# A change to a kernel

A Trainium2 kernel in Tile. Each change is traced through the code before it is run; then its result is given, and at the end why.

## The inputs

From the reference program:

~~~python
D_MODEL = 1024
BATCH = 1
SEQ = 128
DEPTH = 1
DEC_BATCH = 1
DEC_SEQ = 512
PAST_LEN = 256
GRID_W = 64
D_MIX = D_MODEL
D_RWKV = D_MIX // 2
HEAD_A = 64
N_HEADS_A = D_RWKV // HEAD_A
D_FNET = D_MIX // 4
N_FNET_GROUPS = 4
FNET_GW = D_FNET // N_FNET_GROUPS
D_POOL = D_MIX - D_RWKV - D_FNET
POOL_WINDOWS = (2, 4, 8, 16)
POOL_GW = D_POOL // len(POOL_WINDOWS)
DECAY_LORA = 64
AAA_LORA = 64
GATE_LORA = 128
N_DIR = 2
D_FF = 4 * D_MODEL
RMS_EPS = 1e-6
GN_EPS = 64e-5
R_OFF = 0
K_OFF = R_OFF + D_RWKV
V_OFF = K_OFF + D_RWKV
WD_OFF = V_OFF + D_RWKV
AD_OFF = WD_OFF + N_DIR * DECAY_LORA
GD_OFF = AD_OFF + N_DIR * AAA_LORA
SHIFT_END = GD_OFF + GATE_LORA
F_OFF = SHIFT_END
P_OFF = F_OFF + D_FNET
D_IN = P_OFF + D_POOL
kernel_name = "hybrid_rwkv7_fnet_pool_prefix_dit_step"
F32 = jnp.float32
_drawn_inputs = setup_inputs
def setup_inputs(seed: int = 0) -> dict:
    key = jax.random.key(seed)
    ks = jax.random.split(key, 32)
    nrm = lambda k, shape, s: jax.random.normal(k, shape, F32) * s
    D = D_MODEL
    return {
        "x_prompt": nrm(ks[0], (BATCH, SEQ, D), 1.0),
        "x_sample": nrm(ks[1], (DEC_BATCH, DEC_SEQ, D), 1.0),
        "state_wkv": nrm(ks[2], (DEC_BATCH, DEPTH, N_DIR, N_HEADS_A, HEAD_A, HEAD_A), 0.5),
        "c": nrm(ks[3], (DEC_BATCH, D), 1.0),
        "c_ctx": nrm(ks[4], (D,), 1.0),
        "w_ada": nrm(ks[5], (DEPTH, D, 6 * D), 0.5 * D ** -0.5),
        "b_ada": nrm(ks[6], (DEPTH, 6 * D), 0.02),
        "norm1_g": 1.0 + nrm(ks[7], (DEPTH, D), 0.05),
        "w_in": nrm(ks[8], (DEPTH, D, D_IN), D ** -0.5),
        "mu_shift": jax.random.uniform(ks[9], (DEPTH, SHIFT_END), F32),
        "w0": jax.random.uniform(ks[10], (DEPTH, N_DIR, D_RWKV), F32, -6.0, -1.0),
        "w_up": nrm(ks[11], (DEPTH, N_DIR, DECAY_LORA, D_RWKV), 0.1 * DECAY_LORA ** -0.5),
        "a0": nrm(ks[12], (DEPTH, N_DIR, D_RWKV), 0.1),
        "a_up": nrm(ks[13], (DEPTH, N_DIR, AAA_LORA, D_RWKV), 0.1 * AAA_LORA ** -0.5),
        "g_up": nrm(ks[14], (DEPTH, GATE_LORA, D_RWKV), GATE_LORA ** -0.5),
        "k_k": 0.85 + nrm(ks[15], (DEPTH, D_RWKV), 0.05),
        "k_a": 1.0 + nrm(ks[16], (DEPTH, D_RWKV), 0.05),
        "r_k": nrm(ks[17], (DEPTH, N_HEADS_A, HEAD_A), 0.1),
        "ln_x_w": 1.0 + nrm(ks[18], (DEPTH, D_RWKV), 0.05),
        "ln_x_b": nrm(ks[19], (DEPTH, D_RWKV), 0.02),
        "w_fnet": nrm(ks[20], (DEPTH, N_FNET_GROUPS, FNET_GW, FNET_GW), FNET_GW ** -0.5),
        "w_pool": nrm(ks[21], (DEPTH, len(POOL_WINDOWS), POOL_GW, POOL_GW), POOL_GW ** -0.5),
        "pool_scale": 1.0 + nrm(ks[22], (DEPTH, D_POOL), 0.05),
        "w_out": nrm(ks[23], (DEPTH, D_MIX, D), D_MIX ** -0.5),
        "norm2_g": 1.0 + nrm(ks[24], (DEPTH, D), 0.05),
        "w_ff1": nrm(ks[25], (DEPTH, D, D_FF), D ** -0.5),
        "w_ff2": nrm(ks[26], (DEPTH, D_FF, D), D_FF ** -0.5),
        "final_norm_g": 1.0 + nrm(ks[27], (D,), 0.05),
    }
def setup_inputs(seed=0):
    import zlib
    import numpy as np
    out = dict(_drawn_inputs(seed))
    spreads = {}
    factors = {'state_wkv': 6.341,
     'w_up': 6.604,
     'ln_x_w': 8.0,
     'ln_x_b': 48.388,
     'pool_scale': 8.0,
     'norm2_g': 4.065}
    for name, (base, spread) in spreads.items():
        noise = np.random.default_rng([zlib.crc32(name.encode()), seed]).standard_normal(out[name].shape)
        drawn = base * np.exp(spread * noise) if base else spread * noise
        out[name] = __import__('jax').numpy.asarray(drawn.astype(out[name].dtype))
    for name, factor in factors.items():
        out[name] = (out[name] * factor).astype(out[name].dtype)
    return out
~~~

## The kernel

This version passes the check below. Parts that the changes do not touch are left out, as marked.

~~~python
import itertools
import math
from contextlib import ExitStack
from types import SimpleNamespace
import numpy as np
import concourse.bass as bass
import concourse.bacc as bacc
import concourse.tile as tile
from concourse import mybir
from concourse.bass_utils import run_bass_kernel_spmd
F32 = mybir.dt.float32
F32R = mybir.dt.float32r
BF16 = mybir.dt.bfloat16
AF = mybir.ActivationFunctionType
ALU = mybir.AluOpType
PSUM = bass.MemoryType.PSUM
P = 128
D = 1024
KB = 8
NP_ = 128
NS = 512
NT = NP_ + NS
HB = NT // 2
C = 64
NCH = NT // C
NJ = 4
DFF = 4096
K_OFF, V_OFF, WD_OFF, AD_OFF, GD_OFF, F_OFF, P_OFF = 512, 1024, 1536, 1664, 1792, 1920, 2176
DECAY = math.exp(-0.5)
F16 = mybir.dt.float16
HR = (slice(0, 64), slice(64, 128))
FB = 0.7
FC = 0.2
ADAR = 4
CAT = 0.0
NRAW = 4
HOLD = (1, 2)
XF1 = 1
ST0 = (0, 0, 1, 2, 2)
MB = 3
# ... lines 41 to 50 left out
DN = 512
AH = 3
SLT = 1000000000
RD = 90.0
NB = 4
EWI = 0
EWO = 0
EPL = 1
EKD = 0
EPT = 0
ETA = 0
M1 = 0
CPV = 1000000000.0
PB = 1
BN = 4000.0
SPB = 2
PRE = 9
PIN = 1
VLO = 20
UG = 6
URG = 0.4
RB = 2
NW = 4
NP = 2
GDP = 5
BL = 4000.0
MR = 0.15
GAP = 50.0
GAP1 = 350.0
DGAP = 150.0
EPS = 30.0
BP = 4000.0
BE = 400.0
GE = 200.0
SCHED = ("BL", "BP", "MR", "GAP", "GAP1", "DGAP", "EPS", "DN", "LA", "UG", "URG", "BE", "GE", "SLT", "NB", "BN", "PB")
STAGES = [{"BL": 500.0, "LA": 2, "BP": 6000.0, "GE": 100.0}, {"BE": 200.0, "MR": 0, "GE": 200.0}, {"BP": 4000.0, "NB": 4, "EPS": 50.0}, {"UG": 4}]
LATS = dict(PP=0.0, PV=197.0, PS=197.0, PG=197.0, VP=110.0, VV=125.0, VS=130.0, VG=155.0, SP=100.0, SV=130.0, SS=60.0, SG=130.0,
            GP=80.0, GV=70.0, GS=70.0, GG=110.0)
SL = 0.5
WB = 3
NPAD = 1
FPO = 3
TA = 4
SR = 0.5
PR = 0.7
LA = 1
LT = 4
PW = 4
DB = 0.0
DC = 0.5
RS = 1024.0
AHEAD = 4
OPQ = 3
FWB = 5
ENGS = (mybir.EngineType.PE, mybir.EngineType.DVE, mybir.EngineType.Activation, mybir.EngineType.Pool)
LEVELS = (1, 2, 4, 8, 16, 32)
GROUPS = (((0, 1), (2, 3, 4, 5), (6, 7, 8, 9)), ((0, 1), (6, 7, 8, 9), (2, 3, 4, 5)))
PV = {}
_n = 0
for _name, _k in (("b_ada", 48), ("norm1_g", 8), ("mu_shift", 15), ("w0", 8), ("a0", 8), ("k_k", 4), ("k_a", 4),
                  ("r_k", 4), ("ln_x_w", 4), ("ln_x_b", 4), ("pool_scale", 2), ("norm2_g", 8)):
    PV[_name] = _n
    _n += _k
NPV = _n
def constants():
# ... lines 116 to 133 left out
    def dft(n, scale):
        a = 2 * np.pi * ((np.arange(n)[:, None] * np.arange(n)[None, :]) % n) / n
        return np.cos(a) * scale, np.sin(a) * scale
# ... lines 137 to 141 left out
    c["dft_c"] = np.tile(np.concatenate([c6, -s6], 1), (2, 1)).astype(f)
    def cnt(n, w):
        t = np.arange(n)
        return (np.clip(t + w - w // 2, 0, n) - np.clip(t - w // 2, 0, n)).astype(f)
# ... lines 146 to 151 left out
def bc(ap, n):
    a = ap.unsqueeze(1)
    return a.broadcast_to([ap.shape[0], n, ap.shape[1]])
class Clock:
    FIXED = dict(V=68.0, S=51.0, G=155.0, P=0.0)
    RATE = dict(V=1.04, S=0.83, G=2.1, P=0.0)
    DMA = 1900.0
    BW = 180.0
    BWL = 260.0
    def __init__(self):
        self.free = dict.fromkeys("PVSGD", 0.0)
        self.done, self.used, self.slots = {}, {}, {}
        self.end = 0.0
        self.was, self.round = (True, P), False
    def cost(self, e, name, out, a, k):
        n = math.prod(out.shape[1:])
        if e == "P":
            if name == "transpose":
                return 109.0 * n / 128
            w, x = a[:2]
            big = x.shape[0] > 64
            if x.dtype == F32R:
                return n / 2.4 + 13.5
            if x.dtype != F32:
                return n / 2.4 + 2.5 if big else 13.5 * n / C
            if out.shape[0] == 32:
                return 32.0 * n / 128 if n < 512 else 430.0
            if out.shape[0] > 64:
                return max(207.0, n / 0.6 + 5.0) if big else 0.8 * n
            if w.tensor.name.startswith("WW"):
                return 34.0 * n / 128
            return (0.79 if big else 0.85) * n
        if k.get("op") == ALU.pow:
            return 190.0 * n
        if e == "S":
            return (145.0 if name == "activation" else 160.0 if out.shape[0] == 64 else 51.0) + 0.83 * n
        if e == "V" and name in ("tensor_scalar", "scalar_tensor_tensor"):
            ptr = any(hasattr(x, "tensor") for x in a[1:3 if name == "tensor_scalar" else 2])
            fast = name == "tensor_scalar" and a[0].space != PSUM
            return (130.0 if ptr else 68.0) + (0.55 if fast else 1.04) * n
        if e == "V" and out.shape[0] == 64:
            return 150.0 + 1.04 * n
        if e == "G" and name != "tensor_tensor":
            return 180.0 + 0.83 * n
        return self.FIXED[e] + self.RATE[e] * n
    def tile(self, x):
        t = x.tensor
        n = t.name
        if n not in self.done:
            self.done[n] = self.used[n] = 0.0, "P"
            m = getattr(t, "tag_meta", None)
            if m is not None:
                q = self.slots.setdefault(t.cap_key, [])
                q.append(n)
                b = t.bufs or m.bufs
                if len(q) > b:
                    self.done[n] = self.used[q[-1 - b]]
        return n
    def mode(self, name, out, a):
        m = (a[1].shape[0] > 64, out.shape[0] if name != "transpose" else P)
        if m != self.was:
            self.free["P"] += 150.0 if self.round else 100.0
        self.was, self.round = m, name != "transpose" and a[1].dtype == F32R
    def note(self, e, name, out, a, k):
        if e == "P":
            self.mode(name, out, a)
        rd = [self.tile(x) for x in list(a) + list(k.values()) if hasattr(x, "tensor")]
        outs = [self.tile(x) for x in (out, k.get("accum_out")) if x is not None]
# ... lines 220 to 240 left out
    def __init__(self, clock, key, eng):
        self.clock, self.key, self.eng = clock, key, eng
    def __getattr__(self, name):
        fn = getattr(self.eng, name)
        key = dict(S="A").get(self.key, "D") if name == "dma_start" else self.key
        def call(out, *a, **k):
            self.clock.note(key, name, out, a, k)
            return fn(out, *a, **k)
        return call
class Task:
    def __init__(self, gen, clock, ready=0.0, **kw):
        self.gen, self.clock, self.ready, self.state = gen, clock, ready, None
        self.__dict__.update(kw)
    def step(self):
        c = self.clock
        c.end = self.ready
        self.state = next(self.gen, "end")
        self.ready = c.end + RD
        if isinstance(self.state, (int, float)):
            self.ready += self.state
        elif hasattr(self.state, "tensor"):
            self.ready = c.done[self.state.tensor.name][0] + RD
        return self.state != "end"
def build(nc, tc, T):
    es = ExitStack()
    DRAM = bass.MemoryType.DRAM
    clock = Clock()
    V = Timed(clock, "V", nc.vector)
    S = Timed(clock, "S", nc.scalar)
    G = Timed(clock, "G", nc.gpsimd)
    PE = Timed(clock, "P", nc.tensor)
    dma = Timed(clock, "D", nc.sync).dma_start
    mm = PE.matmul
    def pin(start):
        prev = {}
        for i in nc.cur_bb.bb.instructions[start:]:
            if i.engine in ENGS:
                if i.engine in prev:
                    tc.add_manual_dep(i, prev[i.engine], mybir.DependencyInfo(mybir.DependencyClass.NoSync, mybir.DependencyReason.DATA),
                                      reason="program order")
                prev[i.engine] = i.name
    cp = es.enter_context(tc.tile_pool(name="cp", bufs=1))
    wp = es.enter_context(tc.tile_pool(name="wp", bufs=WB))
    dp = es.enter_context(tc.tile_pool(name="dp", bufs=1, space=DRAM))
    psb = es.enter_context(tc.tile_pool(name="psb", bufs=8, space=PSUM))
    def pm():
        return psb.tile([P, 512], F32, tag="b", name="pb")
    ident = cp.tile([P, P], F32, name="ident")
    dma(ident[:], T["ident"])
    ccr = wp.tile([P, 4, P], F32, tag="raw", name="ccr", bufs=RB)[0:16, 0, :]
    dma(ccr, T["cc"])
    prr = wp.tile([P, 4, P], F32, tag="raw", name="prr", bufs=RB)[0:NPV, 0, :]
# ... lines 293 to 298 left out
    def order_after(i, before):
        tc.add_manual_dep(i, before.name, mybir.DependencyInfo(mybir.DependencyClass.NoSync, mybir.DependencyReason.DATA), reason="program order")
    def wsplit(src, c0, hf, lo_eng, raw=None, to=None):
        r = raw
        if r is None:
            r = wp.tile([P, 4, P], F32, tag="raw", name="raw", bufs=RB)
            dma(r[:], src[:, 4 * hf:4 * hf + 4, c0:c0 + P])
        hi, lo = to or [wp.tile([P, 4, P], F32R, tag=n, name=n) for n in ("whi", "wlo")]
        split_copy[0] = S.copy(hi[:], r[:]).ins
        lo_eng.tensor_tensor(lo[:], r[:], hi[:].bitcast(F32), op=ALU.subtract)
        return hi, lo
    def gemm_steps(pss, w, a, kb, first, last, extra=0):
# ... lines 311 to 324 left out
    def gemm_kb(*args):
        for _ in gemm_steps(*args):
            pass
    def gemm(src, c0, a, lo_eng, halves=(0, 1), extra=0):
        pss = [pm(), pm()]
        for n, hf in enumerate(halves):
            w = wsplit(src, c0, hf, lo_eng)
            for i in range(4):
                gemm_kb(pss, w, a, 4 * hf + i, n == 0 and i == 0, n == len(halves) - 1 and i == 3, extra)
        return pss
    prm = cp.tile([P, NPV], F32, name="prm")
# ... lines 336 to 340 left out
    cc = cp.tile([P, 16], F32, name="ccol")
    V.tensor_copy(cc[:], ps0[:, 0:16])
    sgm = cp.tile([P, 16], F32, name="sgm")
    S.activation(sgm[:], cc[:], AF.Tanh, scale=0.5)
    V.tensor_scalar(sgm[:], sgm[:], 0.5, 0.5, op0=ALU.mult, op1=ALU.add)
    sil = cp.tile([P, KB, 32], F32, name="sil")
# ... lines 347 to 349 left out
    def pv(name, i=0, n=1):
        o = PV[name] + i
        return prm[:, o:o + n]
    half = cp.tile([P, 16], F32, name="halfm")
    V.memset(half[:], -0.5)
    mod = cp.tile([P, 48, 2], F32, name="mod")
    def ada_steps(ks, nk, queue):
        todo = [(k, h, k2) for k in ks for h in range(2) for k2 in range(KB // nk)]
        for n, (k, h, k2) in enumerate(todo):
# ... lines 359 to 368 left out
            asb = wp.tile([P, 512], F32, tag="raw", name="asb", bufs=RB)
# ... lines 370 to 378 left out
    def ada_quads(ks, slots, ahead):
        todo = [(k, h, cb, k2) for k in ks for h in range(2) for cb in range(4) for k2 in range(2)]
        place = {}
        def load(n):
            if n < len(todo):
                k, h, cb, k2 = todo[n]
                pool, tag, bufs = slots[n % len(slots)]
                place[n] = pool.tile([P, 4, P], F32, tag=tag, name="wa", bufs=bufs)
                c0 = k * D + 512 * h + P * cb
                dma(place[n][:], T["w_ada"][4 * k2 * P:4 * (k2 + 1) * P, c0:c0 + P].rearrange("(a p) n -> p a n", p=P))
        for n in range(ahead):
            load(n)
        for n, (k, h, cb, k2) in enumerate(todo):
# ... lines 392 to 401 left out
            asb = wp.tile([P, 512], F32, tag="raw", name="asb", bufs=RB)
# ... lines 403 to 411 left out
    def ada_load(pool, k, h, k2, tag):
        r = pool.tile([P, 2, 512], F32, tag=tag, name="wa")
        dma(r[:], T["w_ada"][2 * k2 * P:2 * (k2 + 1) * P, k * D + 512 * h:k * D + 512 * h + 512].rearrange("(a p) n -> p a n", p=P))
        return r
    def mcol(k, b, which):
        return mod[:, 8 * k + b, which:which + 1]
    gs1 = cp.tile([P, 8, 2], F32, name="gs1")
    gs2 = cp.tile([P, 8, 2], F32, name="gs2")
    def gscale(dst, k, gname, b0=0, n=8):
        for i in range(2):
            V.scalar_tensor_tensor(dst[:, b0:b0 + n, i], mod[:, 8 * k + b0:8 * k + b0 + n, i], 1.0, pv(gname, b0, n), op0=ALU.add, op1=ALU.mult)
    SEG = ((0, slice(0, NP_)), (1, slice(NP_, NT)))
    HALF = [slice(h * HB, (h + 1) * HB) for h in range(2)]
    PCS = (slice(0, 512), slice(512, NT))
    mcs = ExitStack()
    mc = mcs.enter_context(tc.tile_pool(name="mc", bufs=1))
    def const(name, shape, dt=F32):
        return mc.tile(shape, dt, name=name)
# ... lines 430 to 438 left out
    XR = [[const(f"xr{d}{i}", [P, C]) for i in range(3)] for d in range(2)]
# ... lines 440 to 442 left out
    ap_ = acs.enter_context(tc.tile_pool(name="ap", bufs=1, side="right"))
    hh = ap_.tile([P, KB, NT + 2], F32R, name="hhi")
    hl = ap_.tile([P, KB, NT + 2], F32R, name="hlo")
    act1 = (hh, hl)
    pads = [ap_.tile([P, NT + 4], F32, name=f"pad{i}") for i in range(NPAD)]
# ... lines 448 to 461 left out
    fpd = [dp.tile([P, NT], F32, name=f"fpd{i}") for i in range(4)]
    ycd = [dp.tile([P, NT], F32, name=f"ycd{i}") for i in range(8)]
    ukd = [[dp.tile([P, NT], F32, name=f"ukd{j}{i}") for i in range(3)] for j in range(NJ)]
    npad = [0]
    def evac(pss, pp, o=0, b=None):
        for (to, ps, cs, i) in ((0, 0, slice(0, NP_), 0), (NP_, 0, slice(NP_, HB), 1), (HB, 1, slice(0, HB), 1)):
            to += 0 if o is None else (1 if to == 0 else 3)
            S.activation(pp[:, to:to + cs.stop - cs.start], pss[ps][:, cs], AF.Identity, bias=(bias(pss) if b is None else b)[:, i:i + 1])
    def bias(pss):
        if id(pss) not in biases:
            biases.clear()
            b = mp.tile([P, 2], F32, tag="bi", name="bi", bufs=2)
            S.copy(b[:], pss[1][:, HB:HB + 2])
            biases[id(pss)] = b
        return biases[id(pss)]
    biases = {}
    def shift_a(mi, pp, q, eng):
        eng.tensor_tensor(q[:, 0:NP_], pp[:, 0:NP_], pp[:, 2:NP_ + 2], op=ALU.add)
        eng.tensor_tensor(q[:, NP_:NT], pp[:, NP_ + 2:NT + 2], pp[:, NP_ + 4:NT + 4], op=ALU.add)
        V.tensor_scalar(q[:], q[:], hmu[:, mi:mi + 1], None, op0=ALU.mult)
    def shift_b(mi, pp, q, out):
        om = omu[:, mi:mi + 1]
        V.scalar_tensor_tensor(out[:, 0:NP_], pp[:, 1:1 + NP_], om, q[:, 0:NP_], op0=ALU.mult, op1=ALU.add)
        V.scalar_tensor_tensor(out[:, NP_:NT], pp[:, NP_ + 3:NT + 3], om, q[:, NP_:NT], op0=ALU.mult, op1=ALU.add)
    def proj(pool, pss, mi, out, b=None):
        pp = padded(pool)
        evac(pss, pp, b=b)
        shift_a(mi, pp, out, V)
        shift_b(mi, pp, out, out)
    def padded(pool):
        if not padset:
            for n in range(3):
                pp = pool.tile([P, NT + 4], F32, name=f"pp{n}")
                for z in (0, NP_ + 1, NP_ + 2, NT + 3):
                    G.memset(pp[:, z:z + 1], 0.0)
                padset.append(pp)
        padset.append(padset.pop(0))
        return padset[-1]
    padset = []
    def cp(out, ps):
        n = math.prod(out.shape[1:])
        at = clock.done[ps.tensor.name][0] + 197.0
        v, a = (max(clock.free[e], at) + clock.FIXED[e] + clock.RATE[e] * n for e in "VS")
        if v + CPV < a:
            V.tensor_copy(out, ps)
        else:
            S.copy(out, ps)
    def mm2(lhsT, rhs):
        r = []
        for cs in PCS:
            ps = pm()
            w = cs.stop - cs.start
            mm(ps[:, 0:w], lhsT, rhs[:, cs], start=True, stop=True)
            r.append((cs, ps[:, 0:w]))
        return r
    def fnet(fp):
        dftc = fp.tile([P, P], F32, name="dftc")
        S.dma_start(dftc[:], T["dft_c"])
        dftp = fp.tile([P, 2 * P], F32, name="dftp")
        S.dma_start(dftp[:], T["dft_p"])
        wfn = fp.tile([P, 2, C], F32, name="wfn")
        S.dma_start(wfn[:], T["w_fnet"].rearrange("(b g) c d -> (g c) b d", g=2))
        cw = fp.tile([P, 2, 2, P], F32, name="cw")
        G.memset(cw[:], 0.0)
        yield wfn[:]
        for fb in range(2):
            ps = pm()
            for g in range(2):
                R = HR[g]
# ... lines 531 to 533 left out
            for g in range(2):
                R = HR[g]
                S.copy(cw[R, fb, :, g * C:(g + 1) * C], ps[R, 0:P].rearrange("p (a b) -> p a b", b=C))
        dss = []
        def load(t):
            dss.append(fp.tile([P, 2 * H1], F32, tag="ds", name="ds", bufs=2))
            S.dma_start(dss[-1][:], T["dft_s"][t * P:(t + 1) * P, :])
# ... lines 541 to 543 left out
        for fb in range(2):
            f = fp.tile([P, NT], F32, tag="f", name="f", bufs=2)
            S.dma_start(f[:], fpd[fb][:])
            yield f[:]
            gt = fp.tile([P, 5, 2, P], F32, tag="gt", name="gt")
# ... lines 549 to 553 left out
            y = fp.tile([P, NT], F32, tag="yf", name="yf")
# ... lines 555 to 568 left out
            sn = fp.tile([P, H1], F32, tag="sn", name="sn")
# ... lines 570 to 575 left out
    def pool_mix(fp):
        wpl = fp.tile([P, 2, P], F32, name="wpl")
# ... lines 578 to 581 left out
        for pb in range(2):
            x = fp.tile([P, NT], F32, name=f"px{pb}")
            S.dma_start(x[:], fpd[2 + pb][:])
            rc = fp.tile([P, NT], F32, name=f"rc{pb}")
# ... lines 586 to 588 left out
        for pb in range(2):
# ... lines 590 to 594 left out
            def doubling(shape, n, src, sl, tag):
                def new():
                    return fp.tile(shape, F32, tag=tag, name=tag, bufs=2)
# ... lines 598 to 613 left out
            dd = fp.tile([P, NT], F32, tag="dd", name="dd")
# ... lines 615 to 617 left out
            for g in range(2):
                R = HR[g]
# ... lines 620 to 631 left out
    mp = mcs.enter_context(tc.tile_pool(name="mp", bufs=1))
    def tmp(tag, w=NT, bufs=1):
        return mp.tile([P, NT], F32, tag=tag, name=tag, bufs=bufs)[:, 0:w]
    KRV = ((K_OFF, 4), (0, 0), (V_OFF, 8))
    def rsq_bcast(sq, op0, s1, op1, s2):
# ... lines 637 to 640 left out
        st = mp.tile([P, 20], F32, tag="st", name="st", bufs=2)
# ... lines 642 to 644 left out
        A = tmp("sq")
# ... lines 646 to 655 left out
    def first():
        with tc.tile_pool(name="pq", bufs=1) as pq:
            c = {n: mp.tile([P, NT], F32, tag="u" + n, name=n, bufs=2) for n in "krv"}
# ... lines 659 to 662 left out
            def wload(b, hf):
                ws[b, hf] = wp.tile([P, 4, P], F32, tag="raw", name="raw", bufs=RB) if b >= NRAW else pq.tile([P, 4, P], F32, name=f"w{b}{hf}") if b < 3 else w3[:, hf]
                c0 = early[b][0]
                if c0 == AD_OFF:
                    for q in range(2):
                        dma(ws[b, hf][:, :, HR[q]], w_in[:, 4 * hf:4 * hf + 4, c0 + C * (1 - q):c0 + C * (2 - q)])
                else:
                    dma(ws[b, hf][:], w_in[:, 4 * hf:4 * hf + 4, c0:c0 + P])
            def load(n=4):
                for _ in range(n):
                    wa.append(ada_load(pq, *todo.pop(0), atags.pop(0)))
            if XF1:
                for t in range(5):
                    xt.append(pq.tile([P, D], F32, name=f"x{t}", tag=f"x{t}"))
                    dma(xt[t][:], xin[t])
                load()
            else:
                load()
                for t in range(5):
                    xt.append(pq.tile([P, D], F32, name=f"x{t}", tag=f"x{t}"))
# ... lines 683 to 690 left out
            if NRAW > 3:
                w3 = pq.tile([P, 2, 4, P], F32, tag="x0", name="w3")
# ... lines 693 to 697 left out
            def section(n):
                for _ in range(n):
                    next(ada, None)
            ada = itertools.chain(ada, itertools.repeat("end"))
            bsteps = (x for f in (0,) for x in biasing())
            def mids(*plan):
                for n in plan:
                    yield from range(n % 100)
                    if n >= 100:
                        next(b, None)
                    elif next(ada, None) == "end":
                        next(bsteps, None)
                    yield
            xT = pq.tile([P, KB, NT], F32, name="xT")
            def norm(t):
                st = pq.tile([P, 2], F32, tag="st", name="st", bufs=3)
                S.activation(hh[:, 0:2, 0:512] if t % 2 else hh[:, 2:4, 0:512], xt[t][:].rearrange("p (a b) -> p a b", a=2), AF.Square, accum_out=st[:, 0:1])
                V.tensor_scalar(st[:, 0:1], st[:, 0:1], 1.0 / D, 1e-6, op0=ALU.mult, op1=ALU.add)
                G.tensor_tensor(st[:, 1:2], st[:, 0:1], half[:, 0:1], op=ALU.pow)
                return st
            def scale(t, st):
                V.tensor_scalar(xt[t][:], xt[t][:], st[:, 1:2], None, op0=ALU.mult)
            def turn(t):
                pss = []
                for q in range(2):
                    ps = pm()
                    for i in range(4):
                        kb = 4 * q + i
                        PE.transpose(ps[:, i * P:(i + 1) * P], xt[t][:, kb * P:(kb + 1) * P], ident[:])
                    pss.append(ps)
                for q in range(2):
                    (V.tensor_copy if q else S.copy)(xT[:, 4 * q:4 * q + 4, t * P:(t + 1) * P], pss[q][:].rearrange("p (a b) -> p a b", a=4))
            def hsplit(ks):
                for kb in ks:
                    for i, cs in SEG:
                        S.activation(hh[:, kb, cs], xT[:, kb, cs], AF.Identity, scale=gs1[:, kb, i:i + 1])
                        V.scalar_tensor_tensor(hl[:, kb, cs], xT[:, kb, cs], gs1[:, kb, i:i + 1], hh[:, kb, cs].bitcast(F32),
                                               op0=ALU.mult, op1=ALU.subtract)
            def shifts():
                S.copy(hh[:, :, NT:NT + 2], mod[:, 0:8, :])
                V.tensor_tensor(hl[:, :, NT:NT + 2], mod[:, 0:8, :], hh[:, :, NT:NT + 2].bitcast(F32), op=ALU.subtract)
            late_b, pps, behind = [], {}, []
            shp = pq.tile([P, KB, 32], F32, name="shp")
            G.memset(shp[:], 0.0)
            def biasing():
# ... lines 743 to 752 left out
                asb = wp.tile([P, 512], F32, tag="raw", name="asb", bufs=RB)
# ... lines 754 to 758 left out
                bi = pq.tile([P, NRAW, 2], F32, name="bia")
# ... lines 760 to 779 left out
            def wide(b, hf, eng=G):
                split[b, hf] = wsplit(None, 0, 0, eng, ws[b, hf])
# ... lines 782 to 855 left out
    def begin(j, c=None):
# ... lines 857 to 859 left out
        for i, n in enumerate("krv" if not given else ""):
            c[n] = mp.tile([P, NT], F32, tag="u" + n, name=n, bufs=2)
            S.dma_start(c[n][:], ukd[j][i][:])
        for d in range(2):
            s = mp.tile([P, C], F32, tag="s0", name="s0", bufs=4)
# ... lines 865 to 872 left out
        nkk = mp.tile([P, NT], F32, tag="nkk", name="nkk", bufs=2)
# ... lines 874 to 878 left out
        c["kds"] = mp.tile([P, NT], F32, tag="kds", name="kds", bufs=2)
        c["y"] = mp.tile([P, NT], F32, tag="y", name="y", bufs=2)
        vt = mp.tile([P, 5, 2, C], F32, tag="vt", name="vt", bufs=2)
# ... lines 882 to 896 left out
    def task(gen, ready=None, **kw):
        return Task(gen, clock, clock.end if ready is None else ready, **kw)
    def step(q):
        t = q[0]
        if not t.step():
            q.remove(t)
            if q and q is not gemms:
                q[0].ready = max(q[0].ready, t.ready)
    tail = [None]
    lm2 = lmask[:].rearrange("p a b c -> p (a b c)")
    def in_rest():
# ... lines 908 to 911 left out
        def load():
            if loads:
                c0, hf = loads.pop(0)
                return wsplit(w_in, c0, hf, G if EWI else V)
        w = load()
        for j, i, off, mi in blocks:
# ... lines 918 to 931 left out
            u = sg if j == -1 else ap_.tile([P, NT], F32, tag="shq", name="shq", bufs=2)
            if j is None:
                evac(pss, u, None)
                def finish(i=i, u=u):
                    yield
                    S.dma_start(fpd[i][:], u[:])
# ... lines 938 to 958 left out
    def prep(c, d, g, pool, out):
# ... lines 960 to 968 left out
        def gtmp(tag, bufs=1):
            return mp.tile([P, 4 * C], F32, tag=tag, name=tag, bufs=bufs)[:, 0:w]
        def c3(ap):
            return ap.rearrange("p (a b) -> p a b", b=C)
        def s4(ap):
            return ap.rearrange("p (a t b) -> p a t b", t=2, b=C)
# ... lines 975 to 987 left out
        L = gtmp("t1")
        if d == 0:
            V.tensor_tensor_scan(L, rmask[:, 0:w], t0, 0.0, op0=ALU.mult, op1=ALU.add)
        else:
            V.tensor_tensor_scan(L[:, ::-1], rmask[:, 0:w], t0[:, ::-1], 0.0, op0=ALU.mult, op1=ALU.add)
        yield
        Pt = gtmp("t2")
        S.activation(Pt, L, AF.Exp)
        kd = gtmp("t5")
        if EKD:
            S.activation(kd, ta, AF.Identity, scale=hka[:, j:j + 1], bias=oka[:, j:j + 1])
        else:
            V.tensor_scalar(kd, ta, hka[:, j:j + 1], oka[:, j:j + 1], op0=ALU.mult, op1=ALU.add)
        G.tensor_tensor(kd, kd, k[:, cs], op=ALU.mult)
        yield
        IP = gtmp("t0")
        S.activation(IP, L, AF.Exp, scale=-1.0)
        G.tensor_scalar(ta, ta, -0.5, -0.5, op0=ALU.mult, op1=ALU.add)
        (G if ETA else V).tensor_tensor(ta, ta, nkk[:, cs], op=ALU.mult)
        yield
        P3, n3 = c3(Pt), c3(nkk[:, cs])
        pc = pool.tile([P, 4], F32, tag="pc", name="pc", bufs=8)
        AR = pool.tile([P, 2, 4, C], F32, tag="AR", name="AR")
        BK = pool.tile([P, 2, 4, C], F32, tag="BK", name="BK")
        G.tensor_scalar(pc[:, 0:n], P3[:, :, C - 1 if d == 0 else 0], 1.0, None, op0=ALU.mult)
        if d == 0:
            V.tensor_tensor(AR[:, 0, 0:n, 1:C], n3[:, :, 1:C], P3[:, :, 0:C - 1], op=ALU.mult)
            G.tensor_scalar(AR[:, 0, 0:n, 0:1], n3[:, :, 0:1], 1.0, None, op0=ALU.mult)
        else:
            V.tensor_tensor(AR[:, 0, 0:n, 0:C - 1], n3[:, :, 0:C - 1], P3[:, :, 1:C], op=ALU.mult)
            G.tensor_scalar(AR[:, 0, 0:n, C - 1:C], n3[:, :, C - 1:C], 1.0, None, op0=ALU.mult)
        G.tensor_tensor(AR[:, 1, 0:n, :], c3(r[:, cs]), P3, op=ALU.mult)
        yield
        V.tensor_tensor(BK[:, 0:n2, 0::3, :], s4(ta), s4(IP), op=ALU.mult)
        V.tensor_tensor(BK[:, 0:n2, 1:3, :], s4(kd), s4(IP), op=ALU.mult)
        if c0 not in c["kdone"]:
            c["kdone"].add(c0)
            G.tensor_scalar(c["kds"][:, cs], kd, 1.0, None, op0=ALU.mult)
        else:
            G.tensor_tensor(c["kds"][:, cs], c["kds"][:, cs], kd, op=ALU.add)
        yield
        out.append((pc, AR, BK))
    def group(c, d, g, pool, pc, AR, BK):
        j, vt = c["j"], c["vt"]
# ... lines 1032 to 1037 left out
        def gtile(shape, tag, dt=F32, bufs=None):
            return pool.tile([P] + list(shape), dt, tag=tag, name=tag, **(dict(bufs=bufs) if bufs else {}))
        def s4(ap):
            return ap.rearrange("p (a t b) -> p a t b", t=2, b=C)
        def v4(ps, wd, m=n):
            return ps[:, 0:m * wd].rearrange("p (a b) -> p a b", b=wd)
        EB = gtile([2, 4, 3 * C], "EB")
        BKc = BK[:].rearrange("p a s b -> p (a s b)")
        pss = [pm(), pm()]
        for l in range(n):
            for h in range(2):
                mm(pss[h][:, l * P:(l + 1) * P], BKc[HR[h], l * P:(l + 1) * P], AR[HR[h], :, l, :], start=True, stop=True)
        for h in range(2):
            V.tensor_tensor(EB[:, h, 0:n, 0:P], v4(pss[h], P), bc(cmask[:, d, :], n), op=ALU.mult)
        yield
        U = n2 * 2
        NB = gtile([4, C], "NB", F16)
        for i in range(2):
            R = HR[i]
            V.tensor_tensor(NB[R, 0:U, :].rearrange("p (a h) b -> p h a b", h=2), EB[R, :, i:n:2, 0:C],
                            i2[R].unsqueeze(1).unsqueeze(1).broadcast_to([64, 2, n2, C]), op=ALU.add)
        ps = pm()
        for l in range(n):
            PE.transpose(ps[:, l * P:(l + 1) * P], BKc[:, l * P:(l + 1) * P], ident[:])
        cp(EB[:, :, 0:n, P:3 * C], ps[:, 0:n * P].rearrange("p (l h b) -> p h l b", h=2, b=C))
        W1 = gtile([2, 2, 4, C], "W1")
        AMV, XF = W1[:, 0], W1[:, 1]
        ps = pm()
        for l2 in range(n2):
            PE.transpose(ps[:, l2 * P:(l2 + 1) * P], AR[:, 0, 2 * l2:2 * l2 + 2, :].rearrange("p a b -> p (a b)"), ident[:])
        cp(AMV[:, 0:n2, 0::2, :], s4(ps[:, 0:n2 * P]))
        yield NB[:]
        def units():
            for u in range(U):
                for i in range(2):
                    yield u, i, HR[i]
        def diag(lhs, rhs, o=0):
            for u, i, R in units():
                mm(ps[R, (o + u) * C:(o + u + 1) * C], lhs[R, u, :], rhs(u, R), start=True, stop=True)
        XX = gtile([2, 4, C], "XX", F16)
        X, XT = XX[:, 0], XX[:, 1]
        ps = pm()
        diag(NB, lambda u, R: i16[R])
        V.tensor_tensor(X[:, 0:U, :], v4(ps, C, U), bc(lmask[:, d, 0, :], U), op=ALU.mult)
        G.tensor_tensor(XT[:, 0:U, :], NB[:, 0:U, :], bc(lmask[:, 1 - d, 0, :], U), op=ALU.mult)
        ps = pm()
        for l2 in range(n2):
            for h in range(2):
                for i in range(2):
                    o = (2 * l2 + h) * C
                    mm(ps[HR[i], o:o + C], EB[HR[1 - i], h, 2 * l2 + i, 0:C], vt[HR[1 - i], c0 // 2 + l2, h, :], start=True, stop=True)
        cp(AMV[:, 0:n2, 1::2, :], s4(ps[:, 0:n2 * P]))
        ZV = gtile([2, 2, P], "ZV")
        for i in range(2):
            S.dma_start(ZV[HR[1 - i], 0:n2, i, :], vt[HR[1 - i], c0 // 2:c0 // 2 + n2].rearrange("p a h b -> p a (h b)"))
        yield X
        for li in range(1, len(LEVELS)):
            last = li == len(LEVELS) - 1
            ps = pm()
            diag(NB, lambda u, R: X[R, u, :])
            p1 = gtile([4, C], "P1", F16)
            V.tensor_tensor(p1[:, 0:U, :], v4(ps, C, U), bc(lmask[:, d, li, :], U), op=ALU.mult)
            yield p1[:]
# ... lines 1101 to 1107 left out
            else:
                cp(XF[:, :, 0:U, :], both)
                Y16 = gtile([4, C], "Y16", F16)
                cp(Y16[:, 0:U, :], both[:, 1])
                yield
        XI = gtile([4, C], "XI", bufs=1)
        V.scalar_tensor_tensor(XI[:, 0:U, :], XF[:, 0, 0:U, :], -RS, bc(ik[:], U), op0=ALU.mult, op1=ALU.add)
        ps = pm()
        for u, i, R in units():
            l, h = 2 * (u // 2) + i, u % 2
            mm(ps[R, u * C:(u + 1) * C], EB[R, h, l, 0:C], XF[R, 0, u, :], start=True, stop=True)
        R16 = gtile([4, C], "P1", F16)
        V.scalar_tensor_tensor(R16[:, 0:U, :], v4(ps, C, U), RS, XI[:, 0:U, :], op0=ALU.mult, op1=ALU.add)
        yield
        ps = pm()
        for u, i, R in units():
            mm(ps[R, u * C:(u + 1) * C], R16[R, u, :], Y16[R, u, :], start=True, stop=True)
        YF = XF[:, 1]
        V.scalar_tensor_tensor(YF[:, 0:U, :], v4(ps, C, U), 1.0 / RS, YF[:, 0:U, :], op0=ALU.mult, op1=ALU.add)
        yield
        ps = pm()
        for u, i, R in units():
            l2, h = u // 2, u % 2
            mm(ps[R, u * P:(u + 1) * P], YF[R, u, :], AMV[R, l2, 2 * h:2 * h + 2, :].rearrange("p a b -> p (a b)"), start=True, stop=True)
        wz = ps[:, 0:U * P].rearrange("p (u x b) -> p u x b", x=2, b=C)
        WW = gtile([4, C], "WW")
        cp(WW[:, 0:U, :], wz[:, :, 0])
        for i in range(2):
            cp(ZV[HR[i], 0:n2, i, :].rearrange("p a (h b) -> p a h b", b=C), wz[HR[i], :, 1].rearrange("p (a h) b -> p a h b", h=2))
        yield
        OO = gtile([4, P], "OO", bufs=NW)
        pss = [pm(), pm()]
        for l2 in range(n2):
            for h in range(2):
                for i in range(2):
                    mm(pss[i][HR[h], l2 * P:(l2 + 1) * P], WW[HR[i], 2 * l2 + h, :], EB[HR[i], h, 2 * l2 + i, C:3 * C], start=True, stop=True)
        for i in range(2):
            p4 = v4(pss[i], P, n2)
            V.tensor_tensor(OO[:, i:n:2, 0:C], p4[:, :, 0:C], AR[:, 1, i:n:2, :], op=ALU.add)
            V.tensor_tensor(OO[:, i:n:2, C:P], p4[:, :, C:P], bc(i2[:], n2), op=ALU.add)
        order = list(range(n) if d == 0 else range(n - 1, -1, -1))
        ps = pm()
        for l in range(n):
            for h in range(2):
                mm(ps[HR[h], l * C:(l + 1) * C], EB[:, h, l, P:3 * C], ZV[:, l // 2, l % 2, h * C:(h + 1) * C], start=True, stop=True)
        ZP = gtile([4, C], "ZP", bufs=NW)
        V.tensor_tensor(ZP[:, 0:n, :], v4(ps, C), pc[:, 0:n].unsqueeze(2).broadcast_to([P, n, C]), op=ALU.mult)
        yield
        yield "chain"
        def nextx():
            x = XR[d][nxr[d] % 3]
            nxr[d] += 1
            return x
        if g == 0:
            x = nextx()
            G.memset(x[:], 0.0)
            c[d]["x"] = x
        elif g == 1:
            ps = pm()
            for q in range(2):
                mm(ps[HR[q], 0:C], c[d]["s0"][HR[q], :], ident[HR[q], HR[q]], start=True, stop=True)
            x = nextx()
            V.tensor_copy(x[:], ps[:, 0:C])
            c[d]["x"] = x
        psy = pm()
        for l in range(n):
            for h in range(2):
                mm(psy[HR[h], l * C:(l + 1) * C], ZV[:, l // 2, l % 2, h * C:(h + 1) * C], EB[:, h, l, C:P], start=l == 0, stop=False)
        if g == 1:
            yield
        for ii, l in enumerate(order):
            x = c[d]["x"]
            if not (g == 2 and ii == n - 1):
                ps = pm()
                for q in range(2):
                    mm(ps[HR[q], 0:C], OO[HR[q], l, C:P], x[HR[q], :], start=True, stop=True)
                xn = nextx()
                V.scalar_tensor_tensor(xn[:], ps[:, 0:C], pc[:, l:l + 1], ZP[:, l, :], op0=ALU.mult, op1=ALU.add)
                c[d]["x"] = xn
            for q in range(2):
                mm(psy[HR[q], l * C:(l + 1) * C], x[HR[q], :], OO[HR[q], l, 0:C], start=False, stop=ii == n - 1)
            yield
        if g == 0:
            x = c[d]["x"]
            ps = pm()
            for q in range(2):
                mm(ps[HR[q], 0:C], x[HR[q], :], ident[HR[q], HR[q]], start=True, stop=True)
            so = gtile([C], "so", bufs=1)
            S.copy(so[:], ps[:, 0:C])
            dma(T["out_state"][d, P * j:P * j + P, :], so[:])
# ... lines 1198 to 1232 left out
    def both(*gens):
        for a, b in itertools.zip_longest(*gens):
            yield b
    def run_groups(todo):
        stages = [SimpleNamespace(**{**{k: globals()[k] for k in SCHED}, **x}) for x in STAGES]
        total = len(todo)
        todo, left, active, prepared, begun = list(todo), {}, [], [], {0}
# ... lines 1240 to 1249 left out
        def one_prep(j, g):
            tok = tokens.pop(0)
            out = []
            yield from itertools.chain(*[prep(ctx[j], d, g, tok, out) for d in range(2)])
            prepared.append((j, g, tok, out, clock.end))
        def gemm_step():
            t = clock.free["P"]
            step(gemms)
            spent[0] += clock.free["P"] - t
        while todo or active or prepared or preps:
# ... lines 1260 to 1264 left out
            for j in range(1, NJ):
                if j not in begun and j in ready and (j == 1 or j - 2 in done):
                    begun.add(j)
                    side.append(task(begin(j), now))
            while prepared and slots and len(active) < NP and "vt" in ctx[prepared[0][0]]:
                j, g, tok, ops, at = prepared.pop(0)
                sl = slots.pop(0)
# ... lines 1272 to 1339 left out
                    def close(j=a.j):
                        yield from post(ctx[j])
                        done.add(j)
# ... lines 1343 to 1350 left out
    first()
    def open_slots(pool, n, ptok, ntok):
        slots.extend([pool] * n)
        tokens.extend([ptok] * ntok)
    pA = mcs.enter_context(tc.tile_pool(name="pA", bufs=4))
    open_slots(pA, 2, mcs.enter_context(tc.tile_pool(name="qA", bufs=TA)), TA // 2)
    def side_pool(name, fn):
        with tc.tile_pool(name=name, bufs=1, side="right") as fp:
            yield from fn(fp)
    def gated(out, ps, h, k, b, in1):
        if h == 0:
            V.scalar_tensor_tensor(out[:, 0:NP_], ps[:, 0:NP_], mcol(k, b, 0), in1[:, 0:NP_], op0=ALU.mult, op1=ALU.add)
            V.scalar_tensor_tensor(out[:, NP_:HB], ps[:, NP_:HB], mcol(k, b, 1), in1[:, NP_:HB], op0=ALU.mult, op1=ALU.add)
        else:
            V.scalar_tensor_tensor(out[:, HB:NT], ps[:, 0:HB], mcol(k, b, 1), in1[:, HB:NT], op0=ALU.mult, op1=ALU.add)
# ... lines 1366 to 1379 left out
    def prepare_out():
        rx = es2.enter_context(tc.tile_pool(name="rx", bufs=1, side="right"))
        ra = mcs.enter_context(tc.tile_pool(name="ra", bufs=1, side="right"))
        x1 = late["x1"] = rx.tile([P, KB, NT], F32, name="x1")
        mh = late["mh"] = ra.tile([P, 4, NT], F32R, name="mh")
        ml = late["ml"] = ra.tile([P, 4, NT], F32R, name="ml")
        loads = [ycd[4 + kb][:] for kb in range(4)] + [x for x in xin]
        place = []
        def load():
            if loads:
                src = loads.pop(0)
                place.append(ra.tile([P, D], F32, tag="xq", name="xq", bufs=2))
                S.dma_start(place[-1][:, 0:src.shape[1]], src)
        load()
        load()
        for kb in range(4):
# ... lines 1396 to 1413 left out
    def second():
        acs.close()
        gemms.append(task(ada_quads((2, 4, 3, 5), [(wp, "whi", WB), (wp, "wlo", WB)], AH)))
        def more():
            yield from side_pool("fp", fnet)
            yield from side_pool("fp2", pool_mix)
            yield from prepare_out()
        slow.append(task(more()))
# ... lines 1422 to 1430 left out
    QW = 4 * HB
    es3 = ExitStack()
    fo = es3.enter_context(tc.tile_pool(name="fo", bufs=1))
    h2h = fo.tile([P, KB, NT + 2], F32R, name="h2h")
    h2l = fo.tile([P, KB, NT + 2], F32R, name="h2l")
    rs = fo.tile([P, NT], F32, name="rs")
    ones = fo.tile([P, 1], F32, name="ones")
# ... lines 1438 to 1441 left out
    with tc.tile_pool(name="mo", bufs=1) as mo:
        mh = mo.tile([P, 4, NT], F32R, name="mh2")
        ml = mo.tile([P, 4, NT], F32R, name="ml2")
        for kb in range(4):
            yc = mo.tile([P, NT], F32, tag="yc", name="yc2", bufs=4)
# ... lines 1447 to 1449 left out
        ssq = mo.tile([P, NT], F32, name="ssq")
        for b in range(KB):
# ... lines 1452 to 1460 left out
            else:
                sq = mo.tile([P, NT], F32, tag="sq", name="sq", bufs=2)
# ... lines 1463 to 1468 left out
        st = mo.tile([P, 10], F32, name="st2")
        V.tensor_scalar(st[:, 0:5], ps[:, 0:5], 1.0 / D, 1e-6, op0=ALU.mult, op1=ALU.add)
        G.tensor_tensor(st[:, 5:10], st[:, 0:5], half[:, 0:5], op=ALU.pow)
        ahead.append(gemm(w_ff1, P, (h2h, h2l), G, extra=2))
        A = mo.tile([P, 5, P], F32, name="rsb")
# ... lines 1474 to 1479 left out
    ffp = es2.enter_context(tc.tile_pool(name="ffp", bufs=1, side="right"))
    fb = es2.enter_context(tc.tile_pool(name="fb", bufs=1, side="right"))
    ops = [[fb.tile([P, 4, HB], F32R, name=f"op{i}{k}") for k in range(2)] for i in range(7)]
    B11, B21, T2, T3, T1, B22, T4 = ops
    last = [None]
    def operands(hp, kb):
        h2 = hp.tile([P, 2, NT], F32, tag="h2", name="h2")
# ... lines 1487 to 1493 left out
        t = hp.tile([P, 4, HB], F32, tag="ts", name="ts")
# ... lines 1495 to 1524 left out
    def stage(fw, pairs):
        todo = [(p, x) for p in pairs for x in ("11", "12", "s2", "s3", "s1", "s4", "22")]
        raws, sums, ready_w = {}, {}, []
        def load(p):
            if p in pairs:
                raws[p] = []
                for k in range(2):
                    r = fw.tile([P, 4, 2, P], F32, tag="rw", name="rw", bufs=4)
                    dma(r[:], w_ff1[:, 4 * k:4 * k + 4, 2 * p * P:2 * (p + 1) * P].rearrange("p k (f c) -> p k f c", f=2))
                    raws[p].append(r)
        def wsum(p, n, x, y, op):
            sums[p, n] = fw.tile([P, 4, P], F32, tag="sw", name="sw", bufs=4)
            V.tensor_tensor(sums[p, n][:], x, y, op=op)
        def blocks(p):
            return [raws[p][k][:, :, f, :] for f in range(2) for k in range(2)]
# ... lines 1540 to 1553 left out
        def prepare_hi(n):
            if n >= len(todo):
                return
            p, x = todo[n]
            w = sums[p, x][:] if x[0] == "s" else blocks(p)[("11", "12", "21", "22").index(x)]
            hi = fw.tile([P, 4, P], F32R, tag="fhi", name="fhi", bufs=6)
            lo = fw.tile([P, 4, P], F32R, tag="flo", name="flo", bufs=6)
            S.copy(hi[:], w)
            if x[0] != "s":
                G.tensor_tensor(lo[:], w, hi[:].bitcast(F32), op=ALU.subtract)
            ready_w.append((hi, lo, w))
        def prepare_lo(n):
            if n < len(todo) and todo[n][1][0] == "s":
                hi, lo, w = ready_w[n - done_w[0]]
                V.tensor_tensor(lo[:], w, hi[:].bitcast(F32), op=ALU.subtract)
        done_w = [0]
        us = {}
        def new(n):
            us[n] = fw.tile([P, HB], F32, tag="us", name="us", bufs=6)
            return us[n][:]
        def square(f, h, p, ps):
            b = (2 * p + f) % KB
            S.activation(ps, ps, AF.Relu)
            S.activation(ps, ps, AF.Square)
            last[0] = S.copy(fh[:, b, HALF[h]], ps).ins
            later.append(lambda: V.tensor_tensor(fl[:, b, HALF[h]], ps, fh[:, b, HALF[h]].bitcast(F32), op=ALU.subtract))
# ... lines 1580 to 1638 left out
    def first_square(pss, b):
        sb = fo.tile([P, 2], F32, tag="sb", name="sb", bufs=3)
# ... lines 1641 to 1651 left out
    def add_out(pss, b):
        for h in range(2):
            gated(x1[:, b, :], pss[h], h, 5, b, x1[:, b, :])
    seconds = {}
    def second(q):
        return [(w_ff2[q], c * P, (fh, fl), 0) for c in range(KB)]
    def prime(q):
        if q not in seconds:
            seconds[q] = stream(second(q))
        next(seconds[q])
    pinned = len(nc.cur_bb.bb.instructions)
    fh = ffp.tile([P, KB, NT], F32R, tag="fh", name="fh")
    fl = ffp.tile([P, KB, NT], F32R, tag="fl", name="fl")
    hp = es3.enter_context(tc.tile_pool(name="hp", bufs=1))
    made = itertools.chain(*[operands(hp, kb) for kb in range(4)])
    left = []
# ... lines 1668 to 1683 left out
    for q in range(4):
        if q:
            fh = ffp.tile([P, KB, NT], F32R, tag="fh", name="fh")
            fl = ffp.tile([P, KB, NT], F32R, tag="fl", name="fl")
# ... lines 1688 to 1692 left out
        for pss in seconds[q]:
# ... lines 1694 to 1706 left out
            if q == 0 and b == FWB and pss:
# ... lines 1708 to 1710 left out
                fw = es3.enter_context(tc.tile_pool(name="fw", bufs=1))
# ... lines 1712 to 1716 left out
    with tc.tile_pool(name="op", bufs=2) as op:
        gf = op.tile([P, D], F32, name="gf", bufs=1)
# ... lines 1719 to 1721 left out
        def part(t, q):
            if q == 0:
                parts[t] = [op.tile([P, 4], F32, tag="st3", name="st3", bufs=5)]
            ps = pm()
            for i in range(4):
                PE.transpose(ps[:, i * P:(i + 1) * P], x1[:, 4 * q + i, t * P:(t + 1) * P], ident[:])
            junk = op.tile([P, 512], F32, tag="junk", name="junk", bufs=1)
            S.activation(junk[:], ps[:], AF.Square, accum_out=parts[t][0][:, q:q + 1])
            parts[t].append(ps)
        def stats(t):
            st = parts[t][0]
            V.tensor_tensor(st[:, 2:3], st[:, 0:1], st[:, 1:2], op=ALU.add)
            V.tensor_scalar(st[:, 2:3], st[:, 2:3], 1.0 / D, 1e-6, op0=ALU.mult, op1=ALU.add)
            G.tensor_tensor(st[:, 3:4], st[:, 2:3], half[:, 0:1], op=ALU.pow)
        def norm_out(t):
            st, *pss = parts.pop(t)
            o = op.tile([P, D], F32, tag="o", name="o", bufs=2)
            for q in range(2):
                qs = slice(q * 512, (q + 1) * 512)
                V.scalar_tensor_tensor(o[:, qs], pss[q][:], st[:, 3:4], gf[:, qs], op0=ALU.mult, op1=ALU.mult)
                if t > 2:
                    dma(outs[t][:, qs], o[:, qs])
            if t <= 2:
                dma(outs[t], o[:])
        old = [x[:].rearrange("p a b -> p (a b)")[:, 512 * i:512 * i + 512].rearrange("p (a b) -> p a b", a=4) for o in ops for x in o for i in range(2)]
        ws = {}
        for lo, hi in ((0, 384), (384, NT)):
# ... lines 1749 to 1752 left out
            for b, kb in order:
                if lo == 0 and kb % 4 == 0:
                    n = 2 * b + kb // 4
                    raw = None
                    if n >= WB:
                        raw = op.tile([P, 4, P], F32, tag="raw", name="raw", bufs=4)
# ... lines 1759 to 1807 left out
OUTS = {"y_prompt": (NP_, D), "y_sample": (NS, D), "out_state": (2, 512, C)}
def kernel(**inputs):
    arrays = layout(inputs)
    nc = bacc.Bacc("TRN2", target_bir_lowering=False, num_devices=1, dynamic_dma_scratch_size=1024)
    T = {}
    for k, v in arrays.items():
        T[k] = nc.dram_tensor(k, v.shape, mybir.dt.from_np(v.dtype), kind="ExternalInput").ap()
    for k, s in OUTS.items():
        T[k] = nc.dram_tensor(k, s, F32, kind="ExternalOutput").ap()
# ... lines 1817 to 1822 left out
~~~

## The check

Each version is built for the chip and then run in the instruction-level simulator with its race detector on. The run must end, and the outputs must be finite and agree with the reference within bounds. A version can fail by a data race, a semaphore race, a deadlock, NaN or inf, wrong values, a read of memory that it has not written, or a refusal by the build. The simulator fills memory that was never written with NaN and refuses most reads of bytes that still belong to an earlier tile. Tile gives a tile its slot at its first write; tiles of one tag take their slots in the order in which the code first writes them, while other ready work may be reordered; a deadlock over slots is found when the kernel is built.

## Change 1, to the kernel above

~~~diff
--- before.py
+++ after.py
@@ -70,8 +70,8 @@
 UG = 6
 URG = 0.4
 RB = 2
-NW = 4
-NP = 2
+NW = 6
+NP = 3
 GDP = 5
 BL = 4000.0
 MR = 0.15
@@ -90,7 +90,7 @@
 WB = 3
 NPAD = 1
 FPO = 3
-TA = 4
+TA = 6
 SR = 0.5
 PR = 0.7
 LA = 1
@@ -178,7 +178,7 @@
                 return 32.0 * n / 128 if n < 512 else 430.0
             if out.shape[0] > 64:
                 return max(207.0, n / 0.6 + 5.0) if big else 0.8 * n
-            if w.tensor.name.startswith("WW"):
+            if n == P and x.tensor.name.startswith("EB"):
                 return 34.0 * n / 128
             return (0.79 if big else 0.85) * n
         if k.get("op") == ALU.pow:
@@ -1008,7 +1008,7 @@
         P3, n3 = c3(Pt), c3(nkk[:, cs])
         pc = pool.tile([P, 4], F32, tag="pc", name="pc", bufs=8)
         AR = pool.tile([P, 2, 4, C], F32, tag="AR", name="AR")
-        BK = pool.tile([P, 2, 4, C], F32, tag="BK", name="BK")
+        BK = pool.tile([P, 2, 4, C], F32, tag="BK", name="BK", bufs=4)
         G.tensor_scalar(pc[:, 0:n], P3[:, :, C - 1 if d == 0 else 0], 1.0, None, op0=ALU.mult)
         if d == 0:
             V.tensor_tensor(AR[:, 0, 0:n, 1:C], n3[:, :, 1:C], P3[:, :, 0:C - 1], op=ALU.mult)
@@ -1060,7 +1060,7 @@
         for l in range(n):
             PE.transpose(ps[:, l * P:(l + 1) * P], BKc[:, l * P:(l + 1) * P], ident[:])
         cp(EB[:, :, 0:n, P:3 * C], ps[:, 0:n * P].rearrange("p (l h b) -> p h l b", h=2, b=C))
-        W1 = gtile([2, 2, 4, C], "W1")
+        W1 = gtile([2, 2, 4, C], "W1", bufs=NW)
         AMV, XF = W1[:, 0], W1[:, 1]
         ps = pm()
         for l2 in range(n2):
@@ -1130,12 +1130,12 @@
             l2, h = u // 2, u % 2
             mm(ps[R, u * P:(u + 1) * P], YF[R, u, :], AMV[R, l2, 2 * h:2 * h + 2, :].rearrange("p a b -> p (a b)"), start=True, stop=True)
         wz = ps[:, 0:U * P].rearrange("p (u x b) -> p u x b", x=2, b=C)
-        WW = gtile([4, C], "WW")
+        WW = XF[:, 0]
         cp(WW[:, 0:U, :], wz[:, :, 0])
         for i in range(2):
             cp(ZV[HR[i], 0:n2, i, :].rearrange("p a (h b) -> p a h b", b=C), wz[HR[i], :, 1].rearrange("p (a h) b -> p a h b", h=2))
         yield
-        OO = gtile([4, P], "OO", bufs=NW)
+        OO = AMV.rearrange("p a b c -> p (a b c)").rearrange("p (l x) -> p l x", x=P)
         pss = [pm(), pm()]
         for l2 in range(n2):
             for h in range(2):
@@ -1150,7 +1150,7 @@
         for l in range(n):
             for h in range(2):
                 mm(ps[HR[h], l * C:(l + 1) * C], EB[:, h, l, P:3 * C], ZV[:, l // 2, l % 2, h * C:(h + 1) * C], start=True, stop=True)
-        ZP = gtile([4, C], "ZP", bufs=NW)
+        ZP = YF
         V.tensor_tensor(ZP[:, 0:n, :], v4(ps, C), pc[:, 0:n].unsqueeze(2).broadcast_to([P, n, C]), op=ALU.mult)
         yield
         yield "chain"
~~~

### Trace

1. The hunks in order.
- `NW = 6`, `NP = 3`: NP bounds `len(active)`; NW is the buffer count of tags.
- `TA = 6`: bufs of pool qA, with `TA // 2` = 3 tokens.
- Clock.cost: a rate test changes from a name starting "WW" to `n == P and x.tensor.name.startswith("EB")`; no memory.
- `BK` gets `bufs=4`; AR stays on the pool default (6 in qA).
- `W1` gets `bufs=NW` = 6 in pool pA.
- `WW` becomes `XF[:, 0]`, `OO` becomes a view of `AMV`, `ZP` becomes `YF` = `XF[:, 1]`. Tags WW, OO and ZP vanish.

2. Shapes of the views. W1 is [P, 2, 2, 4, C], so `AMV = W1[:, 0]` is [P, 2, 4, C] and XF likewise. AMV flattened is 512 columns; "p (l x) -> p l x" with x=128 gives [P, 4, 128], the old OO shape. `XF[:, 0]` and `XF[:, 1]` are [P, 4, C], the shapes of WW and ZP. `AMV.rearrange` and `W1[:, 0]` act on access patterns; merging contiguous a, b, c is legal. Shapes agree.

3. WW over XF[:, 0]. Readers of XF[:, 0]: `V.scalar_tensor_tensor(XI..., XF[:, 0, 0:U, :], -RS, ...)` and the matmuls with rhs `XF[R, 0, u, :]`. Both are issued before `cp(WW[:, 0:U, :], wz[:, :, 0])`. The cp reads PSUM made from YF and AMV, not XF[:, 0]. Afterwards `WW[HR[i], 2 * l2 + h, :]` is read at u = 2*l2+h < U. For n=4, n2=2, U=4, all four slots are written; for n=2, n2=1, U=2, slots 0 and 1. Tile tracks the write after read on W1, so this reuse closes.

4. OO over AMV. AMV's last read is the matmul with rhs `AMV[R, l2, 2 * h:2 * h + 2, :]`, feeding wz. OO writes come after a `yield`, in `V.tensor_tensor(OO[:, i:n:2, 0:C], p4[:, :, 0:C], AR[...])`. All AMV reads are earlier in the same generator, and Tile orders the VectorE write behind those TensorE reads. The OO writes for i=0 cover l=0,2 and for i=1 l=1,3, each with both halves, so with n=4 all 512 columns. For n=2, l=0,1 cover 256 columns, and the chain reads `OO[HR[q], l, ...]` for l<n only. No stale AMV column is read.

5. ZP over YF. YF is read as lhsT in the wz matmuls; ZP is written after the OO block. Does anything read YF later? The next matmul uses WW, EB, then EB with ZV. None reads YF. `ZP[:, l, :]` for l<n is written at `ZP[:, 0:n, :]`. With U = n2*2 = n, extents match. It closes.

6. Does any other group stage read XF after that? Omitted lines 1101 to 1107 come before `XF` is filled by cp. `both` at the last level is a PSUM view. `Y16` is a separate tile. Nothing after ZP uses AMV or XF under the old names in the printed part of group; the printed chain lines use OO, ZP, ZV, EB, x, pc. Lines 1198 on are unseen.

7. Lifetime of slots. Pool pA has bufs=4. Per group() call, one generator is one direction. With two directions per active group, NP=3 gives 6 generators alive. W1 with 6 bufs matches 6. Other pA tags keep 4: EB, NB, XX, ZV, P1, Y16, with XI and so at 1. EB and ZV are read in the chain: `EB[:, h, l, C:P]` and `ZV[...]` in the psy matmuls, issued when the chain starts. OO and ZP are read for the length of the chain. Hence the original gave OO and ZP NW=4 = 2*NP buffers, and EB and ZV four as well. Now three active groups need six EB at once, if all three can be between EB creation and the chain's psy matmuls.

8. Can that happen? `while prepared and slots and len(active) < NP` also needs `slots`. `open_slots(pA, 2, ..., TA // 2)` puts two entries of pA in slots; the tokens grow from 2 to 3. So active groups number at most min(NP, slots), unless a slot is given back while its group stays active. `sl = slots.pop(0)` takes one per group. Unless a slot is given back before the group leaves active, only two groups run at once, as before; the release is in omitted lines 1272 to 1339. The name and the NP/slots split suggest a slot may be returned when a group reaches "chain", while it stays active. In that case a third group would start its EB while chaining groups still read EB. The first-write of a fifth EB needs the first EB's release, whose readers are the psy matmuls at the chain's start.

9. Would that wait form a cycle? Engines follow program order under `pin`. The fifth EB's write waits for the release of EB 1, whose last reader is the psy matmul of the first group. If that matmul is traced later than the fifth EB write on the same in-order path, a deadlock is found at build. The previous setting NP=2, two slots, EB bufs 4 gave exact fit. With slots gating at two, the fifth EB occurs only after a slot is released; where the release is after the psy matmuls, it closes. The release line is left out, so neither form is settled. W1, by contrast, is now alive until the end of the chain, and has 6 buffers, matching OO's former role of NW.

10. BK with `bufs=4` in qA. prep allocates per (j, g) two BKs, one per direction, and holds a token. Three tokens allow six sets of AR and BK. AR is read at OO, late (`AR[:, 1, i:n:2, :]`), so six AR suit three tokens. BK is read only by `BKc` in the first two stages of group: the pss matmuls and the transposes. With tokens = 3, prep of a third group writes BKs 5 and 6, which need release of BKs 1 and 2. Is a third prep possible while the first two groups' BK are not yet read? `one_prep` pops `tokens.pop(0)`; tokens are three at start. If the first two preps land in `prepared` and are started at once (slots two, NP three), their first group stages follow before the third prep's BK writes only by the scheduling order. prep has several yields before BK (t1, t2, t0, AR), and started groups step in between by the clock.

11. Could the third prep's BK be written in trace order before group 1 starts? Group 1 must also satisfy `"vt" in ctx[...]`. The preps condition is in omitted lines 1260 to 1264 and 1272 to 1339. Preps that are finished wait for slots, for `len(active) < NP` and for `"vt"`. When both slots are in use by groups past their second stage, BK 1 to 4 are read already, and the third prep's BK fits. The fourth prep needs a token, given back late or at the group's end. Then prepared-but-unstarted holds at most one with two slots in use: 2 BKs live, plus one starting. Four suffice: tokens 3 minus two running groups is one waiting. The tight case is two newly started groups whose BK is unread while a third prep writes. Only an order of several whole steps in which a group does not advance would meet it.

12. Pool space. pA per partition: loses WW 4×1 KiB, OO 4×2 KiB, ZP 4×1 KiB = 16 KiB, gains W1 two × 4 KiB = 8 KiB. qA gains two AR (2 KiB each) = 4 KiB, BK stays at 4. pc is 8. Net is 4 KiB less, so no space problem arises.

13. `pc` has `bufs=8`; the holders of the three tokens have up to six. XR has 3 buffers per direction as fixed tiles: `nextx` rotates by direction. With three groups in chain the rotation is shared by chain order as before; c[d]["x"] passes between groups, Tile tracks the reuse.

14. PSUM: eight one-bank slots. psy is held for the chain by each direction. If three groups had chains at once, six psy would be held; the gate lines are unseen.

15. Cost hunk: `x` is a[1]; the pattern name exists for tiles, as `startswith` on `tensor.name`. Only EB as rhs with n=128 meets it: the OO matmuls. WW's tensor is now named W1, so the change keeps the cost. No fault.

16. Weighing: the aliasing closes in program order, space falls, W1 and AR counts match three groups. The riskiest new access is the OO write over AMV, closed by the wz matmuls that precede it in the same generator and by Tile's ordering. The remaining risk is a slot deadlock over BK or EB, which rests on unseen gates. The forecast is a pass.

Verdict before the run: it passes the check (chance of passing: 72 in 100).

### Result

The version passed the check.

## Why change 1 passed

A near version was refused by the build:

~~~text
ValueError: Not enough space for pool "qA" with 20.25 kb per partition, max_allocated=0 in MemoryType.SB. There was 16.59375 kb per partition left
  Pool allocated at kernel.py:1356
  line 1818, in kernel: build(nc, tc, T)
  line 1787, in build: es.close()
~~~

From that version to this one:

~~~diff
--- before.py
+++ after.py
@@ -179,5 +179,5 @@
             if out.shape[0] > 64:
                 return max(207.0, n / 0.6 + 5.0) if big else 0.8 * n
-            if w.tensor.name.startswith("WW"):
+            if n == P and x.tensor.name.startswith("EB"):
                 return 34.0 * n / 128
             return (0.79 if big else 0.85) * n
@@ -1061,5 +1061,5 @@
             PE.transpose(ps[:, l * P:(l + 1) * P], BKc[:, l * P:(l + 1) * P], ident[:])
         cp(EB[:, :, 0:n, P:3 * C], ps[:, 0:n * P].rearrange("p (l h b) -> p h l b", h=2, b=C))
-        W1 = gtile([2, 2, 4, C], "W1")
+        W1 = gtile([2, 2, 4, C], "W1", bufs=NW)
         AMV, XF = W1[:, 0], W1[:, 1]
         ps = pm()
@@ -1136,5 +1136,5 @@
             cp(ZV[HR[i], 0:n2, i, :].rearrange("p a (h b) -> p a h b", b=C), wz[HR[i], :, 1].rearrange("p (a h) b -> p a h b", h=2))
         yield
-        OO = gtile([4, P], "OO", bufs=NW)
+        OO = AMV.rearrange("p a b c -> p (a b c)").rearrange("p (l x) -> p l x", x=P)
         pss = [pm(), pm()]
         for l2 in range(n2):
@@ -1151,5 +1151,5 @@
             for h in range(2):
                 mm(ps[HR[h], l * C:(l + 1) * C], EB[:, h, l, P:3 * C], ZV[:, l // 2, l % 2, h * C:(h + 1) * C], start=True, stop=True)
-        ZP = gtile([4, C], "ZP", bufs=NW)
+        ZP = YF
         V.tensor_tensor(ZP[:, 0:n, :], v4(ps, C), pc[:, 0:n].unsqueeze(2).broadcast_to([P, n, C]), op=ALU.mult)
         yield
~~~

Space is where this change could most easily have broken. With `TA = 6` the pool qA holds `AR` 6 × 2 KiB = 12 KiB, `BK` with `bufs=4` 8 KiB, and eight `pc` tiles. At 16 B each, padded to 32 B, these take 0.25 KiB. The sum is the 20.25 kb of the message.

In the near version pA still had `OO = gtile([4, P], "OO", bufs=NW)` at 6 × 2 = 12 KiB and `ZP` at 6 × 1 = 6 KiB, beside `W1` at 4 × 4 = 16 KiB, 34 KiB for the three. That left 16.59375 kb, 3.65625 short.

The passing version makes both tiles views, `OO = AMV.rearrange(...)` and `ZP = YF`. It raises `W1` to six, 24 KiB, which frees 10 KiB, so about 26.6 KiB stand against 20.25.

The reuse holds because the last reads of AMV and YF, the matmuls into `wz`, come earlier in the same generator. Tile orders the later VectorE writes after them. `bufs=NW` gives W1, now live through the chain, the six buffers OO and ZP had in the near version. The deciding rule is the allocator's limit, from the message; the sizes come from the code.

On a chip. No chip run of this version is shown, and a pass in the simulator leaves that open.

The trace in hindsight. The forecast was right. Step 12 decided it: pA loses 16 KiB and gains 8, qA gains 4, so the net is 4 KiB less than the kernel that already fitted; the recount agrees. Steps 3 to 5 closed the overlays by the order of the reads. Steps 6, 8, 9, 11 and 14 rested on left-out lines or a guess: `both` as a PSUM view, the release of slots, the program order that step 9 takes from `pin` although no call of it is printed, the start of a third prep, and the chain gate. The result settles their doubts for this build: no deadlock over EB, BK, W1 or PSUM banks was met. No second fault was named, only possible ones.

To carry over. When buffer counts rise to admit another group in flight, add the growth of every pool against what overlaying dead tiles saves, and check that the overlaid tile has buffers for its longer life and that its old contents are last read before the new write.
